# A change to a kernel

A Trainium2 kernel in raw Bass. Each change is traced through the code before it is run; then its result is given, and at the end why.

## The inputs

From the reference program:

~~~python
D_MODEL = 2048
BATCH = 1
SEQ = 256
DEPTH = 2
N_MIXERS = 2
N_A_LAYERS = (DEPTH + 1) // 2
N_B_LAYERS = DEPTH // 2
SWA_HEADS = 32
SWA_KV_HEADS = 4
SWA_HEAD_DIM = D_MODEL // SWA_HEADS
SWA_GROUP = SWA_HEADS // SWA_KV_HEADS
SWA_WINDOW = 128
SWA_BLOCK = SWA_WINDOW
SWA_QKV_COLS = (SWA_HEADS + 2 * SWA_KV_HEADS) * SWA_HEAD_DIM
DIFF_HEADS = 16
DIFF_HEAD_DIM = D_MODEL // (2 * DIFF_HEADS)
DIFF_V_DIM = 2 * DIFF_HEAD_DIM
Q_BLOCK = 128
MEM_LEN = 256
X_HEADS = 4
X_HEAD_DIM = 128
X_WIDTH = X_HEADS * X_HEAD_DIM
D_FF = 5632
CONV_WIDTH = 3
RMS_EPS = 1e-6
NEG_INF = -1e30
kernel_name = "hybrid_swa_sink_diffattn_memxattn_convffn"
_drawn_inputs = setup_inputs
def setup_inputs(seed: int = 0) -> dict:
    key = jax.random.key(seed)
    ks = iter(jax.random.split(key, 32))
    f32 = jnp.float32
    def normal(shape, scale):
        return jax.random.normal(next(ks), shape, f32) * scale
    def gain(shape):
        return 1.0 + normal(shape, 0.02)
    out_scale = (2.0 * DEPTH) ** -0.5
    return {
        "x": normal((BATCH, SEQ, D_MODEL), 1.0),
        "mem": normal((BATCH, MEM_LEN, D_MODEL), 1.0),
        "norm_mix": gain((DEPTH, D_MODEL)),
        "norm_cross": gain((DEPTH, D_MODEL)),
        "norm_mem": gain((DEPTH, D_MODEL)),
        "norm_ffn": gain((DEPTH, D_MODEL)),
        "norm_final": gain((D_MODEL,)),
        "swa_w_qkv": normal((N_A_LAYERS, D_MODEL, SWA_QKV_COLS), D_MODEL ** -0.5),
        "swa_w_o": normal((N_A_LAYERS, SWA_HEADS * SWA_HEAD_DIM, D_MODEL), (SWA_HEADS * SWA_HEAD_DIM) ** -0.5 * out_scale),
        "swa_sinks": normal((N_A_LAYERS, SWA_HEADS), 0.5),
        "diff_w_qkv": normal((N_B_LAYERS, D_MODEL, 3 * D_MODEL), D_MODEL ** -0.5),
        "diff_w_o": normal((N_B_LAYERS, DIFF_HEADS * DIFF_V_DIM, D_MODEL), (DIFF_HEADS * DIFF_V_DIM) ** -0.5 * out_scale),
        "diff_lambda_q1": normal((N_B_LAYERS, DIFF_HEAD_DIM), 0.1),
        "diff_lambda_k1": normal((N_B_LAYERS, DIFF_HEAD_DIM), 0.1),
        "diff_lambda_q2": normal((N_B_LAYERS, DIFF_HEAD_DIM), 0.1),
        "diff_lambda_k2": normal((N_B_LAYERS, DIFF_HEAD_DIM), 0.1),
        "diff_subln": gain((N_B_LAYERS, DIFF_V_DIM)),
        "x_w_q": normal((DEPTH, D_MODEL, X_WIDTH), D_MODEL ** -0.5),
        "x_w_kv": normal((DEPTH, D_MODEL, 2 * X_WIDTH), D_MODEL ** -0.5),
        "x_w_o": normal((DEPTH, X_WIDTH, D_MODEL), X_WIDTH ** -0.5 * out_scale),
        "ffn_w_up": normal((DEPTH, D_MODEL, 2 * D_FF), D_MODEL ** -0.5),
        "ffn_conv_w": normal((DEPTH, CONV_WIDTH, 2 * D_FF), CONV_WIDTH ** -0.5),
        "ffn_conv_b": normal((DEPTH, 2 * D_FF), 0.02),
        "ffn_w_down": normal((DEPTH, D_FF, D_MODEL), D_FF ** -0.5 * out_scale),
    }
def setup_inputs(seed=0):
    import zlib
    import numpy as np
    out = dict(_drawn_inputs(seed))
    spreads = {}
    factors = {'norm_mix': 4.917,
     'norm_cross': 8.0,
     'norm_mem': 8.0,
     'norm_ffn': 4.617,
     'norm_final': 2.787,
     'swa_sinks': 3.119,
     'diff_lambda_q2': 8.0,
     'diff_subln': 8.0,
     'ffn_conv_b': 4.715}
    for name, (base, spread) in spreads.items():
        noise = np.random.default_rng([zlib.crc32(name.encode()), seed]).standard_normal(out[name].shape)
        drawn = base * np.exp(spread * noise) if base else spread * noise
        out[name] = __import__('jax').numpy.asarray(drawn.astype(out[name].dtype))
    for name, factor in factors.items():
        out[name] = (out[name] * factor).astype(out[name].dtype)
    return out
~~~

## The kernel

This version passes the check below. Parts that the changes do not touch are left out, as marked.

~~~python
import math
from contextlib import ExitStack
import concourse.bass as bass
from concourse import mybir
F32 = mybir.dt.float32
F32R = mybir.dt.float32r
ALU = mybir.AluOpType
ACT = mybir.ActivationFunctionType
AX_X = mybir.AxisListType.X
P = 128
D_MODEL = 2048
SEQ = 256
# ... lines 13 to 16 left out
TB = SEQ // P
# ... lines 18 to 20 left out
DIFF_GROUP = 4
GROUPS = 4
# ... lines 23 to 25 left out
FF_STEPS = FF_CH // 4
EPS = 1e-6
# ... lines 28 to 30 left out
AHEAD = 3
# ... lines 32 to 34 left out
B_FF = [B_X[0] + 2, None]
B_DIFF = B_FF[0] + 3 * FF_STEPS
# ... lines 37 to 43 left out
def trunk(nc, x, mem, norm_mix, norm_cross, norm_mem, norm_ffn, norm_final,
# ... lines 45 to 48 left out
    with ExitStack() as ctx:
        def sb(name, shape, dt=F32):
            return ctx.enter_context(nc.sbuf_tensor(name, shape, dt))
        def sem(name):
            return ctx.enter_context(nc.semaphore(name))
# ... lines 54 to 57 left out
        xx = sb("xx", [P, CH, 2, SEQ], F32R)
        xhi, xlo = xx[:, :, 0], xx[:, :, 1]
        work = sb("work", [P, 4, 4, SEQ])
        oo = sb("oo", [P, 4, 2, SEQ], F32R)
        ohi, olo = oo[:, :, 0], oo[:, :, 1]
        ckv = sb("ckv", [P, DEPTH, 2, 4 * SEQ])
        pbuf = sb("pbuf", [P, 2, 768])
# ... lines 65 to 70 stand in the diff
        dist_diff = sb("dist_diff", [P, 3 * P])
        gains = sb("gains", [P, P])
        conv = sb("conv", [P, DEPTH, 4, 2 * FF_CH])
        cs = sb("cs", [P, 2, 4, 4])
        slopes = sb("slopes", [P, 12])
        sinks = sb("sinks", [P, SWA_HEADS])
        sinkg = sb("sinkg", [P, SWA_GROUP])
        subln = sb("subln", [P, 1])
# ... lines 79 to 84 left out
        q_sb, k_sb, v_sb, o_sb = (work[:, i] for i in range(4))
# ... lines 86 to 89 left out
        diff_v = v_flat.rearrange("p (b n) -> p b n", b=2)
        last_ohi, last_olo = xhi[:, CH - 4:CH], xlo[:, CH - 4:CH]
        q_flat, k_flat = (work[:, i].rearrange("p c t -> p (c t)") for i in range(2))
# ... lines 93 to 104 left out
        sq = pbuf[:].rearrange("p a n -> p (a n)")[:, 0:1024]
        squared = [ckv[:, 0].rearrange("p a n -> p (a n)"), raw[:, SLOTS - 2].rearrange("p k n -> p (k n)")]
        ssum = ptbuf[:].rearrange("p a n -> p (a n)")
        pair = [ctx.enter_context(nc.psum_tensor(f"pair{i}", [P, 1024], F32)) for i in range(4)]
        PA, PB, PC, PD = pair
# ... lines 110 to 131 left out
        units_used = sem("units_used")
# ... lines 133 to 161 left out
        class Sems:
            def __init__(self, phase, names):
                self.of = {n: sem(f"{phase}_{n}") for n in names.split()}
            def __getitem__(self, name):
                return self.of[name]
# ... lines 167 to 173 stand in the diff
                               "silu gated g_hi g_lo h_added") for l in range(DEPTH)]
        def gain(col):
            return gains[:, col:col + 1]
        def hi_unit(act, b4, j):
            if isinstance(b4, int) and 4 * b4 + j >= UNITS:
                return
            s = j % SLOTS
            act.wait_ge(raw_landed[s], b4 * 16 + 16 * (j // 4 + 1))
            if not (isinstance(b4, int) and 4 * b4 + j < SLOTS):
                act.wait_ge(units_used, b4 * 4 + j - SLOTS + 1)
            act.activation(whi[:, s], raw[:, s], ACT.Copy).then_inc(hi_ready, 1)
        def lo_unit(dve, b4, j):
            if isinstance(b4, int) and 4 * b4 + j >= UNITS:
                return
            s = j % SLOTS
            dve.wait_ge(hi_ready, b4 * 4 + j + 1)
            dve.tensor_tensor(wlo[:, s], raw[:, s], whi[:, s].bitcast(F32), ALU.subtract)\
               .then_inc(lo_ready, 1)
# ... lines 192 to 205 left out
        def square_quarter(act, r, src, cg):
            if cg >= 2 and r < 2:
                act.wait_ge(sq_added, 3 * r + cg - 1)
            part = src[:, 4 * cg:4 * cg + 4].rearrange("p c t -> p (c t)")
            act.activation(squares(r, cg), part, ACT.Square).then_inc(sq_ready, 1)
        def add_quarter(dve, r, cg):
# ... lines 212 to 214 left out
            dve.tensor_tensor(ssum, ssum, squares(r, cg), ALU.add).then_inc(sq_added, 1)
# ... lines 216 to 230 left out
        def root(act, r):
            act.wait_ge(var_ready, r + 1)
            act.activation(ssum[:, 256:512], ssum[:, 0:256], ACT.Sqrt).then_inc(root_ready, 1)
        def rstd_last(dve, r):
            dve.wait_ge(root_ready, r + 1)
            dve.reciprocal(rstd[:, min(r, 1)], ssum[:, 256:512]).then_inc(rstd_ready, 1)
# ... lines 237 to 251 left out
        def proj_unit(pe, b4, j, dst, ahi, alo, kq, first, last, cols=4):
            s = j % SLOTS
            pe.wait_ge(lo_ready, b4 * 4 + j + 1)
            for m in range(cols):
                for k in range(4):
                    w = slice(m * P, (m + 1) * P)
                    ins = triple(pe, dst[:, m * SEQ:(m + 1) * SEQ], whi[:, s, k, w], wlo[:, s, k, w],
                                 ahi[:, 4 * kq + k], alo[:, 4 * kq + k],
                                 start=first and m % 2 == 0 and k == 0, stop=last and k == 3)
            return ins
        def wide_unit(pe, b4, j, banks, act2, kq, last, added=None, count=None):
# ... lines 263 to 274 left out
        def proj_part(pe, b4, j, dst, ahi, alo, k):
            s = j % SLOTS
            pe.wait_ge(lo_ready, b4 * 4 + j + 1)
            for m in range(4):
                w = slice(m * P, (m + 1) * P)
                ins = triple(pe, dst[:, m * SEQ:(m + 1) * SEQ], whi[:, s, k, w], wlo[:, s, k, w],
                             ahi[:, k], alo[:, k], start=m % 2 == 0 and k == 0, stop=k == 3)
            return ins
        def token_unit(pe, b4, j, dst, kq, first, last, c0=0, n=512):
            s = j % SLOTS
            pe.wait_ge(lo_ready, b4 * 4 + j + 1)
            for b in range(TB):
                t = slice(b * P, (b + 1) * P)
                for k in range(4):
                    ins = triple(pe, dst[:, b * n:(b + 1) * n], xhi[:, 4 * kq + k, t],
                                 xlo[:, 4 * kq + k, t], whi[:, s, k, c0:c0 + n], wlo[:, s, k, c0:c0 + n],
                                 start=first and k == 0 and (b == 0 or n == 512), stop=last and k == 3)
            return ins
        def scaled_by_rstd(dve, dst, src, r, factor=1.0):
# ... lines 294 to 298 left out
        def add_to_h(dve, src, nb):
            part = h[:, 4 * nb:4 * nb + 4].rearrange("p c t -> p (c t)")
            return dve.tensor_tensor(part, part, src, ALU.add)
        def scale_out(eng, b, nb):
            eng.wait_ge(rcol_ready, 4 + b)
            eng.wait_ge(y_ready, 4 * b + nb + 1)
            part = y_tokens[nb][:, b]
# ... lines 306 to 312 left out
        def _(sp):
# ... lines 314 to 341 left out
            with sp.Fori(1, 3) as g:
                qcol = sp.snap(g * 512 + 512)
                orow = sp.snap(g * 4 - 4)
                for j in range(8):
                    i = j // 2
                    if j % 2 == 0:
                        src = wq[:, 4 * i:4 * i + 4, bass.ds(qcol, 512)]
                    else:
                        src = wo[:, bass.ds(orow, 4), 512 * i:512 * i + 512]
# ... lines 351 to 379 left out
            with sp.Fori(1, 3) as g:
# ... lines 381 to 385 left out
                for j in range(8):
                    i = j // 2
                    if j % 2 == 0:
                        src = wq[:, 4 * i:4 * i + 4, bass.ds(qcol, 512)]
                    else:
                        src = wo[:, bass.ds(orow, 4), 512 * i:512 * i + 512]
# ... lines 392 to 428 left out
        def _(pe):
# ... lines 430 to 464 left out
            for l in range(DEPTH):
                if l == 1:
                    pe.wait_ge(mem_kv, 1)
                for kq in range(KQ):
# ... lines 469 to 472 left out
                    if l == 0 and kq == 2:
                        pe.wait_ge(gains_landed, 48)
                        pe.wait_ge(mem_copied, 3)
                        pe.transpose(PC[:, 0:P], stage[:, 0:P], ident[:]).then_inc(gains_turned, 1)
# ... lines 477 to 501 left out
            Q0, Q1 = slice(0, P), slice(P, 2 * P)
# ... lines 503 to 517 left out
            def swa_scores(g, j):
                if j % 4 == 0:
                    pe.wait_ge(swa["q_evac"], g * 2 + j // 4 + 1)
                if j == 0:
                    pe.wait_ge(swa["group_ready"], g + 1)
                if not isinstance(g, int) or 8 * g + j >= 2:
                    pe.wait_ge(swa["biased"], g * 8 + j - 1)
                half = slice(64 * (j % 2), 64 * (j % 2) + 64)
                dst = PC[:, 512 * (j % 2):512 * (j % 2) + 384]
# ... lines 527 to 537 left out
            def swa_pv(g, j):
# ... lines 539 to 541 left out
                half = slice(64 * (j % 2), 64 * (j % 2) + 64)
# ... lines 543 to 545 left out
                pe.matmul(pv_ps[half, P:2 * P], swa_vg[:, 1], pT[:, 2 * P:3 * P], start=False, stop=True)\
                  .then_inc(swa["pv"], 1)
            def o_unit(s, g, b4, j, nb, with_q):
                if nb == 0:
                    pe.wait_ge(s["o_lo"], g)
                    if s is swa:
                        pe.wait_ge(mem_kv, 4)
                    else:
                        pe.wait_ge(s["k_evac"], g)
                elif with_q:
# ... lines 556 to 562 stand in the diff
                if with_o and not with_q:
                    b4 = B_SWA + 7
                for j in range(8):
                    swa_scores(g, j)
                    if j % 2 == (0 if with_o else 1) and with_q:
                        if j < 2:
                            pe.wait_ge(swa["q_evac"], g * 2 + 2)
# ... lines 570 to 580 left out
                    swa_pv(g, 7)
            swa_group(0, True, False)
            with pe.Fori(1, 3) as g:
                swa_group(g, True, True)
            swa_group(3, False, True)
# ... lines 586 to 592 stand in the diff
            def last_blocks(s, b4):
                for nb, k in ((0, 2), (1, 2), (0, 3), (1, 3)):
                    last_part(s, b4, nb, k)
                for nb in (2, 3):
                    proj_unit(pe, b4, nb, pair[nb], last_ohi, last_olo, 0, True, True)\
                        .then_inc(units_used, 1)
            last_part(swa, B_SWA + 8, 0, 0)
# ... lines 600 to 608 left out
            def cross(l):
                s = crs[l]
                prev = (swa, dif)[l]
                def cross_scores(j):
                    pe.wait_ge(s["q_evac"], j // 2 + 1)
                    if j == 0:
                        pe.wait_ge(prev["h_added"], 16)
# ... lines 616 to 620 left out
                def cross_pv(j):
# ... lines 622 to 629 left out
                    ins.then_inc(s["pv"], 1)
# ... lines 631 to 639 left out
                for kq in range(KQ - 1):
                    pe.wait_ge(x_lo, 4 * X_CROSS[l] + kq + 1)
                    if kq == 0:
                        pe.wait_ge(prev["h_added"], 13)
# ... lines 644 to 679 left out
            def mlp(l):
# ... lines 681 to 697 left out
                def last_down_tokens(b4):
                    pe.wait_ge(s["g_lo"], FF_STEPS)
                    pe.wait_ge(s["summed"], 2 * FF_STEPS)
                    for b in range(TB):
                        t = slice(b * P, (b + 1) * P)
                        for nb in range(4):
                            if b == 0:
                                pe.wait_ge(s["h_added"], 4 * FF_STEPS - 8 + nb + 1)
# ... lines 706 to 717 left out
                def down(i, b4, j0, g2, last=False):
                    pe.wait_ge(s["g_lo"], i + 1)
                    for nb in range(4):
                        if nb == 1:
                            pe.wait_ge(s["summed"], i * 2 + (2 if last else 4))
                        if nb >= 2 or last:
                            pe.wait_ge(s["h_added"], i * 4 + nb - 1)
                        wide_unit(pe, b4, j0 + nb, (GATE_BANKS, UP_BANKS)[nb % 2], g2, 0, True)\
                            .then_inc(units_used, 1)
                def step(i, b4, after_down):
                    if after_down:
                        pe.wait_ge(s["h_added"], i * 4 - (5 if l == 0 else 6))
# ... lines 730 to 737 left out
                    if after_down:
                        pe.wait_ge(s["h_added"], i * 4 - 4)
# ... lines 740 to 745 left out
                pe.wait_ge(crs[l]["h_added"], 2)
                for kq in range(KQ):
# ... lines 748 to 753 left out
                    if l == 1 and kq == 1:
                        pe.wait_ge(crs[l]["h_added"], 4)
# ... lines 756 to 760 left out
                pe.wait_ge(crs[l]["h_added"], 4)
# ... lines 762 to 786 left out
            pe.wait_ge(ffn[0]["h_added"], 4 * FF_STEPS - 1)
            diff_block(B_DIFF, 0, 0, True)
            pe.wait_ge(ffn[0]["h_added"], 4 * FF_STEPS)
            ssq_matmul(pe, R_MIX[1])
            diff_block(B_DIFF + 1, 0, 1)
            turn_rstd(pe, R_MIX[1])
            diff_block(B_DIFF + 2, 0, 2)
            def diff_scores(g, j):
# ... lines 795 to 844 stand in the diff
            for j in range(DIFF_GROUP):
                diff_scores(0, j)
                proj_unit(pe, B_DIFF + 3, j, PA, xhi, xlo, j, j == 0, j == 3).then_inc(units_used, 1)
                if j >= 1:
                    diff_turn(0, j - 1)
# ... lines 850 to 856 stand in the diff
                    if j == 0:
                        pe.wait_ge(dif["q_evac"], g + 1)
                    proj_unit(pe, b4, 2 * j, PA, xhi, xlo, j, j == 0, j == 3).then_inc(units_used, 1)
                    o_unit(dif, g, b4, 2 * j + 1, j, True)
# ... lines 861 to 895 stand in the diff
        @block.scalar
        def _(act):
            act.dma_start(ident[:], const_ident).then_inc(ident_landed, 16)
            for n, a in ((1, norm_cross), (2, norm_mix), (3, norm_ffn)):
# ... lines 900 to 955 left out
            def evac_probs(s, g, per, j, n):
                act.wait_ge(s["pT"], g * per + j + 1)
                if not isinstance(g, int) or per * g + j >= 2:
                    act.wait_ge(s["pv"], g * per + j - 1)
                act.activation(ptbuf[:, j % 2, 0:n], pt_ps[:, 0:n], ACT.Copy).then_inc(s["pT_evac"], 1)
# ... lines 961 to 969 left out
            def swa_o_evac(g, c):
                act.wait_ge(swa["pv"], g * 8 + 2 * c + 2)
# ... lines 972 to 974 left out
            def o_hi_all(s, g, src_ready):
                act.wait_ge(s[src_ready], g * 4 + 4 if src_ready == "o_evac" else g + 1)
                if not isinstance(g, int) or g >= 1:
                    act.wait_ge(s["h_added"], g * 4)
                act.activation(ohi[:], o_sb, ACT.Copy).then_inc(s["o_hi"], 1)
            def o_hi_half(s, i):
                if s is swa:
                    act.wait_ge(s["o_evac"], 12 + 2 * i + 2)
                else:
                    act.wait_ge(s["o_normed"], GROUPS + i)
# ... lines 985 to 1021 left out
            def cross(l):
                s = crs[l]
                def exp(j):
                    act.wait_ge(s["negmax"], j + 1)
                    for b in range(TB):
                        cols, i = slice(b * 256, b * 256 + 256), 2 * (j // 2) + b
# ... lines 1028 to 1064 left out
            def mlp(l):
                s = ffn[l]
                def low_part(n, done, p):
# ... lines 1068 to 1070 left out
                    for i in range(2):
                        src = p[i][:].rearrange("p (m a t) -> p m a t", m=2, a=2)[:, :, 1]
# ... lines 1073 to 1084 left out
                def g_hi(i, dst):
                    act.wait_ge(s["gated"], i + 1)
                    act.activation(dst, yu_sb, ACT.Copy).then_inc(s["g_hi"], 1)
# ... lines 1088 to 1144 left out
            def diff_exp(g, j):
                a = j % 2
                act.wait_ge(dif["negmax"], g * 4 + j + 1)
                for m in range(2):
                    for b, cols in enumerate((slice(384 * m, 384 * m + P), slice(384 * m + P, 384 * m + 3 * P))):
                        i = 2 * m + b
                        ins = act.activation(pbuf[:, a, cols], pbuf[:, a, cols], ACT.Exp,
                                             bias=stat[:, a, 1, i:i + 1], accum_out=stat[:, a, 2, i:i + 1])
                ins.then_inc(dif["exped"], 1)
            def diff_o_evac(g, j):
                act.wait_ge(dif["pv"], g * 4 + j + 1)
                if j == 0 and (not isinstance(g, int) or g >= 1):
                    act.wait_ge(dif["o_lo"], g)
                act.activation(o_sb[:, j], pv_ps, ACT.Copy).then_inc(dif["o_evac"], 1)
            def diff_norm(g):
# ... lines 1160 to 1178 stand in the diff
            def heads_with_one_unit(g, b4, count):
                for j in range(count):
                    hi_unit(act, b4, j + AHEAD)
                    diff_exp(g, j)
                    if j >= 1:
                        evac_probs(dif, g, 4, j - 1, 3 * P)
                    if j >= 2:
# ... lines 1186 to 1192 stand in the diff
                    diff_exp(g, j)
                    hi_unit(act, b4, 2 * j + 1 + AHEAD)
# ... lines 1195 to 1202 stand in the diff
                act.wait_ge(dif["scores"], 16)
# ... lines 1204 to 1228 stand in the diff
        @block.vector
        def _(dve):
            dve.wait_ge(gains_turned, 1)
            dve.tensor_copy(gains[:, 0:32], PB[:, 0:32]).then_inc(gains_copied, 1)
            def copy_mem(cg):
                dve.wait_ge(turned, cg + 1)
                dve.tensor_copy(memT[:, 4 * cg:4 * cg + 4].rearrange("p c t -> p (c t)"), pair[2 + cg % 2][:])\
# ... lines 1236 to 1258 left out
            dve.tensor_copy(gains[:, 32:P], PC[:, 32:P]).then_inc(gains_copied, 1)
# ... lines 1260 to 1264 left out
            def lambda_sums():
                dve.wait_ge(lam_landed, 48)
                pairs = lamv[:].rearrange("p (m a) d -> p m a d", a=2)
                dve.tensor_tensor(pairs[:, :, 0], pairs[:, :, 0], pairs[:, :, 1], ALU.mult).then_inc(lam_step, 1)
                dve.wait_ge(lam_step, 1)
                dve.tensor_reduce(lams[:, 0:2], pairs[:, :, 0], AX_X, ALU.add).then_inc(lam_step, 1)
                dve.tensor_scalar(subln[:], subln[:], 1.0 - LAMBDA_INIT, None, ALU.mult).then_inc(lam_step, 1)
# ... lines 1272 to 1275 left out
            def lambda_difference():
# ... lines 1277 to 1279 left out
                dve.tensor_scalar(nlam[:], nlam[:], -LAMBDA_INIT, None, ALU.add).then_inc(lam_step, 1)
            def evac_mem_k(l):
                dve.wait_ge(units_used, 8 * l + 4)
                scaled_by_rstd(dve, ck[l], PA[:], 0).then_inc(mem_kv, 1)
# ... lines 1284 to 1318 left out
            for t in range(8):
                lo_unit(dve, B_SWA, t + AHEAD)
                if t == 4:
# ... lines 1322 to 1324 left out
                    for kv in range(SWA_KV):
                        src = slice(64 * (kv % 2), 64 * (kv % 2) + 64)
# ... lines 1327 to 1377 left out
            def o_lo_all(s, g):
                dve.wait_ge(s["o_hi"], g + 1)
                dve.tensor_tensor(olo[:], o_sb, ohi[:].bitcast(F32), ALU.subtract).then_inc(s["o_lo"], 1)
            def o_lo_half(s, i):
                part = slice(2 * i, 2 * i + 2)
# ... lines 1383 to 1385 left out
            def add_block(s, b4, j, src, nb):
                dve.wait_ge(units_used, b4 * 4 + j + 1)
                add_to_h(dve, src, nb).then_inc(s["h_added"], 1)
            def swa_group(g, with_q, with_o):
# ... lines 1390 to 1392 left out
                src = [PB, PB, PB, PB] if with_q else [PA, PB, PA, PB]
# ... lines 1394 to 1431 left out
            def add_wide(s, b4, j, p, nb, count):
                dve.wait_ge(units_used, b4 * 4 + j + 1)
                for i in range(2):
                    part = h[:, 4 * nb + 2 * i:4 * nb + 2 * i + 2]
# ... lines 1436 to 1439 left out
                for i in range(2):
                    part = h[:, 4 * nb + 2 * i:4 * nb + 2 * i + 2]
# ... lines 1442 to 1460 left out
            def cross(l):
# ... lines 1462 to 1469 left out
                def maxima(j):
                    cols = slice(2 * (j // 2), 2 * (j // 2) + 2)
# ... lines 1472 to 1478 left out
                def normalize(j):
# ... lines 1480 to 1484 left out
                    for b in range(TB):
                        part = cross_p[:, j, b * 256:(b + 1) * 256]
# ... lines 1487 to 1514 left out
            def final_rows():
                dve.wait_ge(final_gain_landed, 16)
                for b in range(TB):
                    for nb in range(4):
                        part = h_tokens[nb][:, b]
# ... lines 1520 to 1541 left out
            def mlp(l):
                s = ffn[l]
                def evac_u(n, side, chunk, p):
# ... lines 1545 to 1548 left out
                    for i in range(2):
                        high = p[i][:].rearrange("p (m a t) -> p m a t", m=2, a=2)[:, :, 0]
                        part = u_sb[:, 2 * i:2 * i + 2]
# ... lines 1552 to 1569 left out
                def gate_times_up(i):
                    dve.wait_ge(s["silu"], i + 1)
                    dve.wait_ge(s["third_tap"], i * 2 + 2)
                    dve.tensor_tensor(yu_sb, yu_sb, yg_sb, ALU.mult).then_inc(s["gated"], 1)
# ... lines 1574 to 1625 left out
                else:
                    add_block(s, B_FF[l] + 3 * FF_STEPS - 1, -1, PD[:], 3)
                    lo_unit(dve, B_FF[l] + 3 * FF_STEPS - 1, AHEAD)
                    final_rows()
            cross(0)
            mlp(0)
# ... lines 1632 to 1641 stand in the diff
                if t == 4:
                    rstd_first(dve, R_MIX[1])
                    rstd_last(dve, R_MIX[1])
                    dve.wait_ge(rstd_ready, R_MIX[1] + 1)
                    evac_q(dif, 0, 4 * B_DIFF + 4, DIFF_DIM ** -0.5)
                if t == 8:
# ... lines 1648 to 1654 stand in the diff
                dve.wait_ge(dif["scores"], n + 1)
                if not isinstance(g, int) or 4 * g + j >= 2:
                    dve.wait_ge(dif["pT"], n - 1)
                if j == 0 and (not isinstance(g, int) or g >= 1):
                    dve.wait_ge(dif["o_ssq"], g)
                for m in range(2):
                    ins = dve.scalar_tensor_tensor(out=pbuf[:, a, 384 * m:384 * m + 384], in0=dist_diff[:],
                                                   scalar=slopes[:, 8 + j:9 + j],
                                                   in1=PC[:, 512 * m:512 * m + 384], op0=ALU.mult, op1=ALU.add)
                ins.then_inc(dif["biased"], 1)
                dve.wait_ge(dif["biased"], n + 1)
                for m in range(2):
                    dve.tensor_reduce(stat[:, a, 0, 2 * m:2 * m + 1], pbuf[:, a, 384 * m:384 * m + P], AX_X, ALU.max)
                    ins = dve.tensor_reduce(stat[:, a, 0, 2 * m + 1:2 * m + 2],
                                            pbuf[:, a, 384 * m + P:384 * m + 3 * P], AX_X, ALU.max)
                ins.then_inc(dif["maxed"], 1)
                dve.wait_ge(dif["maxed"], n + 1)
                dve.tensor_scalar(stat[:, a, 1, :], stat[:, a, 0, :], -1.0, None, ALU.mult)\
                   .then_inc(dif["negmax"], 1)
            def diff_combine(g, j):
                a = j % 2
                n = g * 4 + j
                dve.wait_ge(dif["exped"], n + 1)
                dve.reciprocal(stat[:, a, 4, :], stat[:, a, 2, :]).then_inc(dif["recips"], 1)
                dve.wait_ge(dif["recips"], n + 1)
                dve.tensor_scalar(stat[:, a, 3, 0:2], stat[:, a, 4, 2:4], nlam[:], None, ALU.mult)\
                   .then_inc(dif["summed"], 1)
                dve.wait_ge(dif["summed"], n + 1)
                for b, c in enumerate((slice(0, P), slice(P, 3 * P))):
                    c1 = slice(c.start + 384, c.stop + 384)
                    ins = dve.tensor_scalar(pbuf[:, a, c1], pbuf[:, a, c1], stat[:, a, 3, b:b + 1], None, ALU.mult)
                ins.then_inc(dif["scaled"], 1)
                dve.wait_ge(dif["scaled"], n + 1)
                for b, c in enumerate((slice(0, P), slice(P, 3 * P))):
                    c1 = slice(c.start + 384, c.stop + 384)
                    ins = dve.scalar_tensor_tensor(out=pbuf[:, a, c], in0=pbuf[:, a, c],
# ... lines 1691 to 1706 stand in the diff
                evac_q(dif, g, q_done, DIFF_DIM ** -0.5)
# ... lines 1708 to 1729 stand in the diff
                    if j >= 1:
# ... lines 1731 to 1767 stand in the diff
            mlp(1)
_INS = ["x", "mem", "norm_mix", "norm_cross", "norm_mem", "norm_ffn", "norm_final",
        "swa_w_qkv", "swa_w_o", "swa_sinks", "diff_w_qkv", "diff_w_o",
        "diff_lambda_q1", "diff_lambda_k1", "diff_lambda_q2", "diff_lambda_k2", "diff_subln",
# ... lines 1772 to 1801 left out
~~~

## The check

Each version is built for the chip and then run in the instruction-level simulator with its race detector on. The run must end, and the outputs must be finite and agree with the reference within bounds. A version can fail by a data race, a semaphore race, a deadlock, NaN or inf, wrong values, a read of memory that it has not written, or a refusal by the build. The simulator fills memory that was never written with NaN and refuses most reads of bytes that still belong to an earlier tile.

## Change 1, to the kernel above

~~~diff
--- before.py
+++ after.py
@@ -65,6 +65,7 @@
         ptbuf = sb("ptbuf", [P, 2, 512])
         rstd = sb("rstd", [P, 2, SEQ])
         rcol = sb("rcol", [P, 2, TB])
+        hcol = sb("hcol", [P, DIFF_GROUP * TB])
         ident = sb("ident", [P, P])
         ones = sb("ones", [P, P])
         dist_swa = sb("dist_swa", [P, 3 * P])
@@ -167,7 +168,7 @@
         MIXER = ("q_evac k_evac group_ready h_added scores biased maxed negmax exped summed recips "
                  "p_ready pT pT_evac pv o_evac o_hi o_lo ")
         swa = Sems("swa", MIXER)
-        dif = Sems("diff", MIXER + "v_evac scaled o_sq o_ssq o_var o_root o_rstd o_normed")
+        dif = Sems("diff", MIXER + "v_evac scaled o_sq o_ssq o_var o_root o_rstd o_spread o_normed")
         crs = [Sems(f"cross{l}", "q_proj q_evac scores maxed negmax exped recips p_ready pT "
                                  "pT_evac pv o_hi o_lo h_added") for l in range(DEPTH)]
         ffn = [Sems(f"ffn{l}", "low_part summed h_half u_ready taps first_tap second_tap third_tap "
@@ -556,7 +557,7 @@
                     pe.wait_ge(s["h_added"], g * 4 - 4 + nb)
                 elif nb >= 2:
                     pe.wait_ge(s["h_added"], g * 4 - 5 + nb)
-                proj_unit(pe, b4, j, PB if with_q else pair[nb % 2], ohi, olo, 0, True, True)\
+                proj_unit(pe, b4, j, PB if with_q else pair[(nb + (s is dif)) % 2], ohi, olo, 0, True, True)\
                     .then_inc(units_used, 1)
             def swa_group(g, with_q, with_o):
                 b4 = g * 2 + (B_SWA + 1) if with_o else B_SWA + 2
@@ -586,7 +587,7 @@
             def last_part(s, b4, nb, k):
                 pe.wait_ge(s["o_lo"], GROUPS + k // 2)
                 if k == 0:
-                    pe.wait_ge(s["h_added"], 11 + nb)
+                    pe.wait_ge(s["h_added"], 12 - nb if s is dif else 11 + nb)
                 ins = proj_part(pe, b4, nb, pair[nb], last_ohi, last_olo, k)
                 if k == 3:
                     ins.then_inc(units_used, 1)
@@ -795,50 +796,67 @@
                 if j == 0:
                     pe.wait_ge(dif["q_evac"], g + 1)
                     pe.wait_ge(dif["k_evac"], g + 1)
-                    if not isinstance(g, int) or g >= 1:
-                        pe.wait_ge(dif["o_var"], g)
+                    if g >= 1:
+                        pe.wait_ge(dif["o_normed"], g)
                 if not isinstance(g, int) or 4 * g + j >= 1:
                     pe.wait_ge(dif["biased"], g * 4 + j)
-                for m in range(2):
-                    half = slice(64 * m, 64 * m + 64)
-                    dst = PC[:, 512 * m:512 * m + 384]
-                    pe.matmul(dst[:, 0:P], q_sb[half, j, Q0], k_sb[half, j, 0:P], start=True, stop=True)
-                    ins = pe.matmul(dst[:, P:3 * P], q_sb[half, j, Q1], k_sb[half, j, :], start=True, stop=True)
+                halves = [slice(64 * m, 64 * m + 64) for m in range(2)]
+                for m, half in enumerate(halves):
+                    pe.matmul(PC[:, 512 * m:512 * m + P], q_sb[half, j, Q0], k_sb[half, j, 0:P],
+                              start=True, stop=True)
+                for m, half in enumerate(halves):
+                    ins = pe.matmul(PC[:, 512 * m + P:512 * m + 3 * P], q_sb[half, j, Q1], k_sb[half, j, :],
+                                    start=True, stop=True)
                 ins.then_inc(dif["scores"], 1)
             def diff_pv(g, j):
                 pe.wait_ge(dif["pT_evac"], g * 4 + j + 1)
                 if not isinstance(g, int) or 4 * g + j >= 1:
                     pe.wait_ge(dif["o_evac"], g * 4 + j)
+                if j == 0:
+                    pe.wait_ge(dif["v_evac"], g + 1)
                 pT = ptbuf[:, j % 2]
                 v = slice(j * P, (j + 1) * P)
                 pe.matmul(pv_ps[:, 0:P], diff_v[:, 0, v], pT[:, 0:P], start=True, stop=True)
                 pe.matmul(pv_ps[:, P:2 * P], diff_v[:, 0, v], pT[:, P:2 * P], start=True, stop=False)
                 pe.matmul(pv_ps[:, P:2 * P], diff_v[:, 1, v], pT[:, 2 * P:3 * P], start=False, stop=True)\
                   .then_inc(dif["pv"], 1)
-            def head_norm_sums(g):
+            def head_norm_sums(src, dst, n):
+                for i in range(n):
+                    ins = pe.matmul(dst[:, i:i + 1], src[:, i * P:(i + 1) * P], ones[:, 0:1], start=True, stop=True)
+                ins.then_inc(dif["o_ssq"], 1)
+            def head_norm_spread(col, dst, n):
+                for i in range(n):
+                    ins = pe.matmul(dst[:, i * P:(i + 1) * P], hcol[:, col + i:col + i + 1].broadcast_to([P, P]),
+                                    ident[:], start=True, stop=True)
+                ins.then_inc(dif["o_spread"], 1)
+            def group_norm_sums(g):
                 pe.wait_ge(dif["o_sq"], g + 1)
-                for b in range(2):
-                    ins = pe.matmul(PC[:, 512 * b:512 * b + 512], ones[:], sq[:, 512 * b:512 * b + 512],
-                                    start=True, stop=True)
-                ins.then_inc(dif["o_ssq"], 1)
+                head_norm_sums(sq, PC, DIFF_GROUP * TB)
+            def group_norm_spread(g):
+                pe.wait_ge(dif["o_rstd"], g + 1)
+                head_norm_spread(0, PC, DIFF_GROUP * TB)
             def diff_turn(g, j):
-                if j == 0:
+                if j == 0 and g < 3:
                     pe.wait_ge(dif["v_evac"], g + 1)
                 turn_probs(dif, g, 4, j, pbuf[:, j % 2], THREE)
             def key_value_blocks(g, b4, j0, behind):
                 for kq in range(KQ):
                     proj_unit(pe, b4, j0 + kq, PB, xhi, xlo, kq, kq == 0, kq == 3)\
                         .then_inc(units_used, 1)
-                    if kq == 0 and behind:
-                        diff_turn(g, 3)
-                        diff_pv(g, 2)
-                    if kq == 1:
+                    if kq == 0:
                         if behind:
+                            diff_turn(g, 3)
+                            diff_pv(g, 2)
+                        else:
                             diff_pv(g, 3)
-                        else:
-                            head_norm_sums(g)
-                    if kq == 2 and behind:
-                        head_norm_sums(g)
+                    if kq == 1 and behind:
+                        diff_pv(g, 3)
+                    if kq == (2 if behind else 1):
+                        group_norm_sums(g)
+                    if kq == (3 if behind else 2):
+                        group_norm_spread(g)
+                if g == 2:
+                    return
                 pe.wait_ge(dif["o_evac"], g * 4 + 4)
                 for kq in range(KQ):
                     token_unit(pe, b4, j0 + 4 + kq, PD, kq, kq == 0, kq == 3).then_inc(units_used, 1)
@@ -850,7 +868,7 @@
                 if j >= 2:
                     diff_pv(0, j - 2)
             key_value_blocks(0, B_DIFF + 3, 4, True)
-            with pe.Fori(1, 3) as g:
+            for g in (1, 2):
                 b4 = g * 4 + (B_DIFF + 2)
                 for j in range(DIFF_GROUP):
                     diff_scores(g, j)
@@ -861,35 +879,58 @@
                     diff_turn(g, j)
                     if j >= 1:
                         diff_pv(g, j - 1)
-                diff_pv(g, 3)
                 pe.wait_ge(dif["h_added"], g * 4)
                 key_value_blocks(g, b4, 8, False)
             def half_norm_sums(i):
                 pe.wait_ge(dif["o_sq"], GROUPS + i)
                 pe.matmul(PC[:, 512 * i:512 * i + 512], ones[:], k_flat[:, 512 * i:512 * i + 512],
                           start=True, stop=True).then_inc(dif["o_ssq"], 1)
+            def value_unit(kq):
+                token_unit(pe, B_DIFF + 13, kq, PA, kq, kq == 0, kq == 3).then_inc(units_used, 1)
             b4 = B_DIFF + 14
-            for j in range(3):
-                diff_scores(3, j)
-                o_unit(dif, 3, b4, j, j, False)
-                if j >= 1:
-                    diff_turn(3, j - 1)
-                if j >= 2:
-                    diff_pv(3, j - 2)
+            def half_norm_sums(i):
+                pe.wait_ge(dif["o_sq"], GROUPS + i)
+                head_norm_sums(k_flat[:, 512 * i:512 * i + 512], PC[:, 512 * i:512 * i + 512], 4)
+            def half_norm_spread(i):
+                pe.wait_ge(dif["o_rstd"], GROUPS + i)
+                head_norm_spread(4 * i, PC[:, 512 * i:512 * i + 512], 4)
+            def o_unit_around_norm(nb, i, spread_at):
+                pe.wait_ge(dif["h_added"], 7 + nb)
+                for k in range(4):
+                    ins = proj_part(pe, b4, nb, pair[1 - nb % 2], ohi, olo, k)
+                    if k == 3:
+                        ins.then_inc(units_used, 1)
+                    if k == 0:
+                        half_norm_sums(i)
+                    if k == spread_at:
+                        half_norm_spread(i)
+            pe.wait_ge(dif["q_evac"], 4)
+            value_unit(0)
+            diff_scores(3, 0)
+            value_unit(1)
+            value_unit(2)
+            diff_scores(3, 1)
+            diff_turn(3, 0)
+            value_unit(3)
+            o_unit(dif, 3, b4, 0, 0, False)
+            diff_scores(3, 2)
+            diff_turn(3, 1)
+            diff_pv(3, 0)
+            pe.wait_ge(dif["v_evac"], 4)
+            o_unit(dif, 3, b4, 1, 1, False)
             diff_scores(3, 3)
             diff_turn(3, 2)
             diff_pv(3, 1)
+            pe.wait_ge(dif["biased"], 16)
+            o_unit_around_norm(2, 0, 3)
+            diff_turn(3, 3)
             diff_pv(3, 2)
-            pe.wait_ge(dif["biased"], 16)
-            half_norm_sums(0)
-            o_unit(dif, 3, b4, 3, 3, False)
-            diff_turn(3, 3)
             diff_pv(3, 3)
-            half_norm_sums(1)
+            o_unit_around_norm(3, 1, 2)
+            last_part(dif, B_DIFF + 15, 1, 0)
+            last_part(dif, B_DIFF + 15, 1, 1)
             last_part(dif, B_DIFF + 15, 0, 0)
-            last_part(dif, B_DIFF + 15, 1, 0)
             last_part(dif, B_DIFF + 15, 0, 1)
-            last_part(dif, B_DIFF + 15, 1, 1)
             last_blocks(dif, B_DIFF + 15)
             cross(1)
             mlp(1)
@@ -1160,19 +1201,24 @@
                 act.wait_ge(dif["pT"], g * 4 + 4)
                 act.wait_ge(dif["o_evac"], g * 4 + 4)
                 act.activation(sq, o_sb.rearrange("p c t -> p (c t)"), ACT.Square).then_inc(dif["o_sq"], 1)
-            def diff_root(g):
-                act.wait_ge(dif["o_var"], g + 1)
-                act.activation(ssum, ssum, ACT.Sqrt).then_inc(dif["o_root"], 1)
+            def diff_root(n, col=0, cols=DIFF_GROUP * TB):
+                act.wait_ge(dif["o_var"], n + 1)
+                part = hcol[:, col:col + cols]
+                act.activation(part, part, ACT.Sqrt).then_inc(dif["o_root"], 1)
             def beside_key_value_blocks(g, b4, j0, behind):
-                for t in range(8):
+                for t in range(4 if g == 2 else 8):
                     hi_unit(act, b4, j0 + t + AHEAD)
-                    if behind and t == 0:
-                        evac_probs(dif, g, 4, 3, 3 * P)
-                        diff_o_evac(g, 2)
+                    if t == 0:
+                        if behind:
+                            evac_probs(dif, g, 4, 3, 3 * P)
+                            diff_o_evac(g, 2)
+                        else:
+                            diff_o_evac(g, 3)
+                            diff_norm(g)
                     if behind and t == 1:
                         diff_o_evac(g, 3)
                         diff_norm(g)
-                    if t == (4 if behind else 3):
+                    if t == (3 if behind else 2):
                         diff_root(g)
                     if t == 5:
                         o_hi_all(dif, g, "o_normed")
@@ -1186,7 +1232,7 @@
                         diff_o_evac(g, j - 2)
             heads_with_one_unit(0, B_DIFF + 3, 4)
             beside_key_value_blocks(0, B_DIFF + 3, 4, True)
-            with act.Fori(1, 3) as g:
+            for g in (1, 2):
                 b4 = g * 4 + (B_DIFF + 2)
                 for j in range(4):
                     hi_unit(act, b4, 2 * j + AHEAD)
@@ -1195,8 +1241,6 @@
                     if j >= 1:
                         diff_o_evac(g, j - 1)
                     evac_probs(dif, g, 4, j, 3 * P)
-                diff_o_evac(g, 3)
-                diff_norm(g)
                 beside_key_value_blocks(g, b4, 8, False)
             def half_squares(i):
                 act.wait_ge(dif["o_evac"], 12 + 2 * i + 2)
@@ -1204,25 +1248,34 @@
                 act.activation(k_flat[:, 512 * i:512 * i + 512],
                                o_sb[:, 2 * i:2 * i + 2].rearrange("p c t -> p (c t)"), ACT.Square)\
                    .then_inc(dif["o_sq"], 1)
-            def half_root(i):
-                act.wait_ge(dif["o_var"], GROUPS + i)
-                part = q_flat[:, 512 * i:512 * i + 512]
-                act.activation(part, part, ACT.Sqrt).then_inc(dif["o_root"], 1)
             b4 = B_DIFF + 14
-            heads_with_one_unit(3, b4, 3)
+            o_hi_all(dif, 2, "o_normed")
+            hi_unit(act, B_DIFF + 13, 0 + AHEAD)
+            hi_unit(act, B_DIFF + 13, 1 + AHEAD)
+            diff_exp(3, 0)
+            hi_unit(act, B_DIFF + 13, 2 + AHEAD)
+            evac_probs(dif, 3, 4, 0, 3 * P)
+            hi_unit(act, B_DIFF + 13, 3 + AHEAD)
+            diff_exp(3, 1)
+            hi_unit(act, b4, 0 + AHEAD)
+            evac_probs(dif, 3, 4, 1, 3 * P)
+            diff_o_evac(3, 0)
+            diff_exp(3, 2)
+            hi_unit(act, b4, 1 + AHEAD)
             evac_probs(dif, 3, 4, 2, 3 * P)
             diff_o_evac(3, 1)
             half_squares(0)
             diff_exp(3, 3)
+            diff_root(3, 0, 4)
+            hi_unit(act, b4, 2 + AHEAD)
+            evac_probs(dif, 3, 4, 3, 3 * P)
             diff_o_evac(3, 2)
-            half_root(0)
-            evac_probs(dif, 3, 4, 3, 3 * P)
             diff_o_evac(3, 3)
+            half_squares(1)
             o_hi_half(dif, 0)
-            half_squares(1)
-            half_root(1)
+            diff_root(4, 4, 4)
+            hi_unit(act, b4, 3 + AHEAD)
             o_hi_half(dif, 1)
-            hi_unit(act, b4, 3 + AHEAD)
             final_blocks(dif, B_DIFF + 15, X_CROSS[1], R_CROSS[1], G_CROSS[1], 12)
             cross(1)
             mlp(1)
@@ -1632,10 +1685,10 @@
             def evac_k(g, done):
                 dve.wait_ge(units_used, done)
                 scaled_by_rstd(dve, k_sb, PB[:], 1).then_inc(dif["k_evac"], 1)
-            def evac_v(g, done):
+            def evac_v(g, done, src):
                 dve.wait_ge(units_used, done)
-                dve.tensor_scalar(diff_v[:, 0], PD[:, 0:512], rcol[:, 1, 0:1], None, ALU.mult)
-                dve.tensor_scalar(diff_v[:, 1], PD[:, 512:1024], rcol[:, 1, 1:2], None, ALU.mult)\
+                dve.tensor_scalar(diff_v[:, 0], src[:, 0:512], rcol[:, 1, 0:1], None, ALU.mult)
+                dve.tensor_scalar(diff_v[:, 1], src[:, 512:1024], rcol[:, 1, 1:2], None, ALU.mult)\
                    .then_inc(dif["v_evac"], 1)
             for t in range(12):
                 lo_unit(dve, B_DIFF, t + AHEAD)
@@ -1648,7 +1701,7 @@
                     copy_rcol(dve, R_MIX[1])
                     dve.wait_ge(rcol_ready, 3)
                     evac_k(0, 4 * B_DIFF + 8)
-            evac_v(0, 4 * B_DIFF + 12)
+            evac_v(0, 4 * B_DIFF + 12, PD)
             def diff_bias_max(g, j):
                 a = j % 2
                 n = g * 4 + j
@@ -1691,16 +1744,16 @@
                                                    scalar=stat[:, a, 4, b:b + 1], in1=pbuf[:, a, c1],
                                                    op0=ALU.mult, op1=ALU.add)
                 ins.then_inc(dif["p_ready"], 1)
-            def diff_norm_first(g):
-                dve.wait_ge(dif["o_ssq"], g + 1)
-                dve.wait_ge(dif["pv"], g * 4 + 4)
-                dve.tensor_scalar(ssum, PC[:], 1.0 / P, EPS, ALU.mult, ALU.add).then_inc(dif["o_var"], 1)
+            def head_norm(n, sums, col, cols):
+                part = hcol[:, col:col + cols]
+                dve.wait_ge(dif["o_ssq"], n + 1)
+                dve.tensor_scalar(part, sums, 1.0 / P, EPS, ALU.mult, ALU.add).then_inc(dif["o_var"], 1)
+                dve.wait_ge(dif["o_root"], n + 1)
+                dve.reciprocal(part, part).then_inc(dif["o_rstd"], 1)
             def diff_norm_last(g):
-                dve.wait_ge(dif["o_root"], g + 1)
-                dve.reciprocal(ssum, ssum).then_inc(dif["o_rstd"], 1)
-                dve.wait_ge(dif["o_rstd"], g + 1)
                 flat = o_sb.rearrange("p c t -> p (c t)")
-                dve.scalar_tensor_tensor(out=flat, in0=flat, scalar=subln[:], in1=ssum, op0=ALU.mult,
+                dve.wait_ge(dif["o_spread"], g + 1)
+                dve.scalar_tensor_tensor(out=flat, in0=flat, scalar=subln[:], in1=PC[:], op0=ALU.mult,
                                          op1=ALU.mult).then_inc(dif["o_normed"], 1)
             def beside_key_value_blocks(g, b4, j0, q_done, behind):
                 dve.wait_ge(dif["scores"], g * 4 + 4)
@@ -1708,22 +1761,28 @@
                 dve.tensor_scalar(slopes[:, 8:12], slopes[:, 8:12], 0.25, None, ALU.mult)\
                    .then_inc(dif["group_ready"], 1)
                 dve.wait_ge(dif["group_ready"], g + 1)
-                for t in range(8):
+                for t in range(3 if g == 2 else 8):
                     lo_unit(dve, b4, j0 + t + AHEAD)
+                    if t == (3 if behind else 2):
+                        head_norm(g, PC[:, 0:DIFF_GROUP * TB], 0, DIFF_GROUP * TB)
                     if t == (4 if behind else 3):
-                        diff_norm_first(g)
                         diff_norm_last(g)
                     if t == 4:
                         evac_k(g + 1, b4 * 4 + j0 + 4)
                     if t == 5:
                         o_lo_all(dif, g)
-                evac_v(g + 1, b4 * 4 + j0 + 8)
+                if g == 2:
+                    diff_norm_last(g)
+                    evac_k(g + 1, b4 * 4 + j0 + 4)
+                    lo_unit(dve, b4, j0 + 3 + AHEAD)
+                else:
+                    evac_v(g + 1, b4 * 4 + j0 + 8, PD)
             for j in range(4):
                 diff_bias_max(0, j)
                 lo_unit(dve, B_DIFF + 3, j + AHEAD)
                 diff_combine(0, j)
             beside_key_value_blocks(0, B_DIFF + 3, 4, 4 * B_DIFF + 16, True)
-            with dve.Fori(1, 3) as g:
+            for g in (1, 2):
                 b4 = g * 4 + (B_DIFF + 2)
                 for j in range(4):
                     diff_bias_max(g, j)
@@ -1731,37 +1790,43 @@
                         add_block(dif, b4, 2 * j - 1, PB[:], j - 1)
                     lo_unit(dve, b4, 2 * j + AHEAD)
                     diff_combine(g, j)
+                    if j == 3:
+                        add_block(dif, b4, 7, PB[:], 3)
                     lo_unit(dve, b4, 2 * j + 1 + AHEAD)
-                add_block(dif, b4, 7, PB[:], 3)
                 beside_key_value_blocks(g, b4, 8, b4 * 4 + 7, False)
-            def half_norm_first(i):
-                dve.wait_ge(dif["o_ssq"], GROUPS + i)
-                dve.tensor_scalar(q_flat[:, 512 * i:512 * i + 512], PC[:, 512 * i:512 * i + 512],
-                                  1.0 / P, EPS, ALU.mult, ALU.add).then_inc(dif["o_var"], 1)
             def half_norm_last(i):
-                part = q_flat[:, 512 * i:512 * i + 512]
-                dve.wait_ge(dif["o_root"], GROUPS + i)
-                dve.reciprocal(part, part).then_inc(dif["o_rstd"], 1)
-                dve.wait_ge(dif["o_rstd"], GROUPS + i)
                 out = o_sb[:, 2 * i:2 * i + 2].rearrange("p c t -> p (c t)")
-                dve.scalar_tensor_tensor(out=out, in0=out, scalar=subln[:], in1=part, op0=ALU.mult,
-                                         op1=ALU.mult).then_inc(dif["o_normed"], 1)
+                dve.wait_ge(dif["o_spread"], GROUPS + i)
+                dve.scalar_tensor_tensor(out=out, in0=out, scalar=subln[:], in1=PC[:, 512 * i:512 * i + 512],
+                                         op0=ALU.mult, op1=ALU.mult).then_inc(dif["o_normed"], 1)
             b4 = B_DIFF + 14
-            for j in range(4):
-                diff_bias_max(3, j)
-                if j >= 1:
-                    add_block(dif, b4, j - 1, pair[(j - 1) % 2][:], j - 1)
-                if j < 3:
-                    lo_unit(dve, b4, j + AHEAD)
-                    diff_combine(3, j)
-            half_norm_first(0)
+            o_lo_all(dif, 2)
+            lo_unit(dve, B_DIFF + 13, 0 + AHEAD)
+            diff_bias_max(3, 0)
+            lo_unit(dve, B_DIFF + 13, 1 + AHEAD)
+            diff_combine(3, 0)
+            lo_unit(dve, B_DIFF + 13, 2 + AHEAD)
+            diff_bias_max(3, 1)
+            lo_unit(dve, B_DIFF + 13, 3 + AHEAD)
+            diff_combine(3, 1)
+            evac_v(3, 4 * (B_DIFF + 14), PA)
+            lo_unit(dve, b4, 0 + AHEAD)
+            diff_bias_max(3, 2)
+            add_block(dif, b4, 0, PB[:], 0)
+            diff_combine(3, 2)
+            diff_bias_max(3, 3)
+            add_block(dif, b4, 1, PA[:], 1)
+            head_norm(3, PC[:, 0:4], 0, 4)
             diff_combine(3, 3)
             half_norm_last(0)
+            add_block(dif, b4, 2, PB[:], 2)
             o_lo_half(dif, 0)
-            half_norm_first(1)
-            add_block(dif, b4, 3, PB[:], 3)
+            lo_unit(dve, b4, 1 + AHEAD)
+            head_norm(4, PC[:, 512:516], 4, 4)
+            lo_unit(dve, b4, 2 + AHEAD)
             half_norm_last(1)
             o_lo_half(dif, 1)
+            add_block(dif, b4, 3, PA[:], 3)
             lo_unit(dve, b4, 3 + AHEAD)
             final_blocks(dif, B_DIFF + 15, X_CROSS[1], R_CROSS[1], G_CROSS[1], 12, (0, 1, 2, 3))
             cross(1)
~~~

### Trace

1. The diff in order.
 - SBUF `hcol` [P, 8] and semaphore `o_spread` are added.
 - `o_unit` and `last_part` swap PA and PB for `dif`, with new `h_added` thresholds.
 - `diff_scores` waits `o_normed` and interleaves its halves. `diff_pv` gains a `v_evac` wait.
 - Norm sums become one-column matmuls into PC, followed by a spread matmul. `key_value_blocks` is rescheduled and returns early at g=2.
 - Three `Fori(1, 3)` become Python loops.
 - Group 3 on PE computes V into PA among the heads, with the norm inside O units 2 and 3.
 - ACT and DVE are reordered to match, and the `ssum`/`q_flat` norm scratch goes away.

2. Norm arithmetic. `head_norm_sums` uses `src[:, i*P:(i+1)*P]` as stationary and `ones[:, 0:1]` as moving, so column i holds each token's sum over 128 features, on the token's partition. Eight columns cover c=0..3 times b=0..1, the `"p c t -> p (c t)"` order of `o_sb`. The spread uses a broadcast column as stationary and `ident` as moving: out[m,n] = hcol[n], the factor of token n on every feature partition. The chunk order matches. Every matmul has start=True and none accumulates; the Trainium skill's PSUM page says the flag clears bits, not data, so earlier columns of the bank survive.

3. `hcol` ordering. DVE writes it after `o_ssq` n+1, ACT roots it after `o_var`, DVE inverts it after `o_root`, and PE reads it after `o_rstd`. Its next write waits for a later `o_ssq`, issued on PE after the old spread; the skill's tensor page states matmuls complete in order. Does the spread overwrite sums still being read? `o_rstd` comes after the DVE read, so no.

4. Removed `pv` wait in `diff_norm_first`: it protected `ssum`, which is `ptbuf`, from being overwritten under `diff_pv`. The new code writes no `ssum` there. Later users of `ssum` follow `o_lo_half(dif, 1)`, behind `o_evac` 16, hence behind all pv matmuls.

5. `diff_scores`: m=0 uses bank 0 of PC and m=1 uses bank 1, so different row groups keep separate banks. The increment is on the last matmul. The `o_normed` g wait orders it after the DVE read of the spread.

6. Groups 0 and 1, unit offsets from 4*B_DIFF. At g=0 the K units are 16..19. ACT root comes after hi 22, which needs unit 18 used; PE uses 18 before the sums. Hi 23 needs unit 19, used before the spread; DVE then runs lo 23 and `diff_norm_last`. At g=1 the K units are 32..35: hi 37 needs unit 33, used before the sums; hi 38 needs unit 34, used before the spread. No cycle. `sq` lies over pbuf; `diff_norm` waits `pT` 4g+4, and the next `diff_bias_max` waits `o_ssq` g.

7. Group 2, K units 48..51. DVE runs lo 51, 52, 53 and `head_norm(2)`. Hi 53 needs unit 49, used before the sums. The spread follows unit 50. Then come `diff_norm_last`, `evac_k` after unit 51, and lo 54. ACT makes hi 51..54 and then `o_hi_all` on `o_normed` 3. `o_lo_all` brings `o_lo` to 3. V evacuation is deferred, and PD gets no tokens.

8. Group 3 unit numbering. ACT hi: 55..58 through `B_DIFF + 13`, then 59..62. DVE lo: the same sequence. PE: V 52..55, O units 56..59, then 60 and 61. These are consecutive with no repeat, and the V weights keep their old stream position.

9. Can group 3 deadlock?
 - PE runs V0 and scores 0 (`k_evac` 4, `o_normed` 3), then V1, V2. ACT passes hi 56 after V0 and hi 57 after V1. DVE runs lo 55, bias 0, lo 56, combine 0.
 - Scores 1 needs `biased` 13; turn 0 needs `p_ready` 13. V3 needs lo 55, already issued. Hi 59 needs V3, and `evac_v` waits for count 56.
 - O0 needs lo 56; scores 2 needs bias 1; turn 1 needs combine 1; pv 0 needs `v_evac` 4. DVE issues `evac_v` right after combine 1, with V3 already issued on PE, so it is reachable.
 - O1 needs lo 57; scores 3 needs bias 2, which precedes `add_block` 0. Turn 2 needs combine 2, and bias 3 follows.
 - `half_squares(0)` waits scores 16 ahead of `diff_exp(3, 3)`; scores 3 needs only `biased` 15. It passes.

10. Remaining chain. PE waits `biased` 16, takes unit 58 k=0, then the sums on `o_sq` 4. DVE's `head_norm(3)` precedes combine 3; its root sits on ACT after exp 3, which needs only negmax 16. Then k=1..3 and the spread. Combine 3 feeds turn 3; hi 61 needs unit 57. pv 2 and pv 3 alternate with ACT's o evacuations, and `half_squares(1)` gives `o_sq` 5. Sums 1 follow k=0 of unit 59, and lo 59 was issued early. ACT's `o_hi_half(0)` needs `o_normed` 4, which DVE gives without unit 59. Root 4 follows, then the spread after k=2, k=3, and `add_block` 3. Hi 62 needs unit 58. No cycle.

11. PSUM in group 3. PA held Q, and PE waits `q_evac` 4 before V0. O1 writes PA after `v_evac` 4. O0 writes PB after `k_evac` 4. Unit 58 writes PB after `h_added` 9 (8 plus block 0, read from PB). Unit 59 writes PA after 10. `last_part` nb=1 on PB waits 11, set by block 2; nb=0 on PA waits 12, set by block 3. `last_blocks` puts PC and PD behind `o_lo` 5, after the last norm read. Does sums 1 meet `half_norm_last(0)`? It writes bank 1 of PC while DVE reads bank 0.

12. Aliases. `last_ohi` lies over x chunks 12..15, which V3 reads. `o_hi_half(0)` waits `o_normed` 4, behind half sums issued after V3. `diff_v` is rewritten after count 56, past pv(2,3). `half_squares` overwrites K after scores 16. `ohi` stays untouched until units 58 and 59 finish, since the halves use `last_ohi`.

13. Counts. With three group increments and two halves, `o_ssq`, `o_var`, `o_root`, `o_rstd`, `o_spread` and `o_normed` all end at 5, matching the waits at 4 and 5. `o_unit_around_norm` splits k, but `proj_part` starts at k=0 and stops at k=3; the inserted matmuls touch only PC.

14. Operands. `scalar_tensor_tensor` has one PSUM input; stationary and moving operands are SBUF fp32. `hcol` adds 32 bytes. The bodies of `turn_probs` and `final_blocks` are left out, and nothing printed contradicts their use.

15. The riskiest new access is V in PA, shared with Q and O1; `q_evac` 4 and `v_evac` 4 close it. No fault found, so the forecast is a pass, with slight doubt over the zero-step stationary operand and the omitted lines.

Verdict before the run: it passes the check (chance of passing: 86 in 100).

### Result

The version passed the check. It also gave the right result on a Trainium2 chip.

## Why change 1 passed

A near version failed with a data race:

~~~text
PsumBankConflict: PSUM bank conflict (core 0): DVE READ(pair0) and the earlier PE WRITE(pair0) both use PSUM bank 0, partitions 0-31, and nothing orders them: the earlier instruction is PE instruction #2270 and engine DVE is only synchronized with PE instructions through #2249.
Prior Instruction I-2836 :  PE Matmult out=[dt.float32@pair0_set+256:[[1024, 128], [1, 256]]] in=[dt.float32r@oo_set:[[2048, 128], [1, 256]], dt.float32r@whi_set+2176:[[8192, 128], [1, 128]]] start_tensor_calc=False stop_tensor_calc=False tile_size=(128, 128) tile_position=(0, 0) 
[cut]
~~~

From that version to this one:

~~~diff
--- before.py
+++ after.py
@@ -558,5 +558,5 @@
                 elif nb >= 2:
                     pe.wait_ge(s["h_added"], g * 4 - 5 + nb)
-                proj_unit(pe, b4, j, PB if with_q else pair[1 - nb % 2], ohi, olo, 0, True, True)\
+                proj_unit(pe, b4, j, PB if with_q else pair[(nb + (s is dif)) % 2], ohi, olo, 0, True, True)\
                     .then_inc(units_used, 1)
             def swa_group(g, with_q, with_o):
~~~

The easiest break is `o_unit`, shared by both mixers. Diff mode needs swapped banks: V is in PA until `evac_v(3, 4 * (B_DIFF + 14), PA)`, so O block 0 goes to PB, and the new DVE code reads `PB[:]` for block 0 and `PA[:]` for block 1. The swa side must not move: its DVE code has `src = [PB, PB, PB, PB] if with_q else [PA, PB, PA, PB]`. `pair[(nb + (s is dif)) % 2]` gives PA, PB for swa and PB, PA for dif.

The near version's `pair[1 - nb % 2]` swapped swa too. PE then put block 0 in PB and block 1 in PA, while DVE, released by block 0's unit, read PA. The message fits: a DVE read of `pair0` against a PE write from `oo_set`, DVE synchronized only through #2249, the write #2270. `whi_set+2176` is 2048 + 128, slot 1, hence block 1. The DVE instruction is not named, but the one line that differs gives other banks only for swa with `with_q` false, which is swa group 3; for dif both forms give PB, PA.

The message gives the rule that an engine pair on one PSUM bank and partitions must be ordered. The Trainium skill's PSUM page says such an overlap raises `PSUM_COLLISION` on the chip. The near version on a chip: not run.

The trace in hindsight. The forecast was right. Step 11 closes the diff side: PB for block 0, PA for block 1, with `h_added` 9, 10, 11 and 12. No step checks that swa still matches its `[PA, PB, PA, PB]`, which is where the near version broke, so the reasons are incomplete.

Step 1 is false: "`o_unit` and `last_part` swap PA and PB for `dif`". `last_part` keeps `pair[nb]`; only its wait changes, to `12 - nb`, and `o_unit` gets no new threshold.

Steps 6, 7, 9 and 10 rest on a slot count of 4 that is left out; the message's stride 8192 over 2048 per slot agrees. The passing simulator and chip runs settle the doubt over the zero-step stationary operand for this kernel.

To carry over. When a helper shared by two phases gets a new PSUM bank choice, check for each caller that the reader on the other engine names the same bank for the same block, including the caller that the change was not meant to alter.
